# A change to a kernel

A Trainium2 kernel in raw Bass. Each change is traced through the code before it is run; then its result is given, and at the end why.

## The inputs

From the reference program:

~~~python
D_MODEL = 1024
BATCH = 1
SEQ = 512
DEPTH = 1
DEC_BATCH = 8
DEC_SEQ = 4
PAST_LEN = 256
PAGE_SIZE = 128
N_META = 16
EPS = 1e-6
D_FF = 2816
NH_M = 4
DH_M = D_MODEL // NH_M
D_M = NH_M * DH_M
CONV_W = 4
CHUNK_M = 64
NH_D = 8
DH_D = D_MODEL // (2 * NH_D)
DK_D = 2 * DH_D
DV_D = 2 * DH_D
D_D = NH_D * DV_D
ROT_DIM = DH_D // 4
ROPE_THETA = 500000.0
Q_BLOCK = 128
IN_WIDTHS = (D_M, D_M, NH_M, NH_M, NH_D * DK_D, NH_D * DK_D, D_D, D_MODEL, D_MODEL)
N_IN = sum(IN_WIDTHS)
kernel_name = "mlstm_diffattn_gated_hybrid_step"
~~~

The reference program's inputs, by name, type and shape:

~~~text
x_prompt: float32 [1, 512, 1024]
x_sample: float32 [8, 4, 1024]
cache_k: float32 [1, 20, 128, 8, 128]
cache_v: float32 [1, 20, 128, 8, 128]
page_table: int32 [8, 2]
state_C: float32 [1, 8, 4, 256, 256]
state_n: float32 [1, 8, 4, 256]
state_m: float32 [1, 8, 4]
state_conv: float32 [1, 8, 3, 1024]
meta_tokens: float32 [16, 1024]
ffn1_norm: float32 [1, 1024]
ffn1_w_gate: float32 [1, 1024, 2816]
ffn1_w_up: float32 [1, 1024, 2816]
ffn1_w_down: float32 [1, 2816, 1024]
mix_norm: float32 [1, 1024]
w_in: float32 [1, 1024, 7176]
conv_w: float32 [1, 4, 1024]
conv_b: float32 [1, 1024]
w_mq: float32 [1, 4, 256, 256]
w_mk: float32 [1, 4, 256, 256]
w_mv: float32 [1, 4, 256, 256]
b_igate: float32 [1, 4]
b_fgate: float32 [1, 4]
mlstm_norm: float32 [1, 4, 256]
lambda_q1: float32 [1, 64]
lambda_k1: float32 [1, 64]
lambda_q2: float32 [1, 64]
lambda_k2: float32 [1, 64]
subln: float32 [1, 128]
w_proj_a: float32 [1, 1024, 1024]
w_proj_b: float32 [1, 1024, 1024]
w_out: float32 [1, 1024, 1024]
ffn2_norm: float32 [1, 1024]
ffn2_w_gate: float32 [1, 1024, 2816]
ffn2_w_up: float32 [1, 1024, 2816]
ffn2_w_down: float32 [1, 2816, 1024]
final_norm: float32 [1024]
~~~

## The kernel

This version passes the check below. Parts that the changes do not touch are left out, as marked.

~~~python
from collections import namedtuple
from contextlib import ExitStack
import numpy as np
import concourse.bass as bass
from concourse import mybir
D = 1024
SEQ, NMETA, NB, DSEQ = 512, 16, 8, 4
PAST, PAGE = 256, 128
DFF = 2816
HM, DHM = 4, 256
HD, DHD = 8, 64
ROT, THETA = 16, 500000.0
EPS = 1e-6
LAMBDA_INIT = 0.2
NP_ = SEQ + NMETA
NS = NB * DSEQ
T = NP_ + NS
H2 = T // 2
DT = D // 128
# ... lines 20 to 22 left out
OFF_XM, OFF_OM, OFF_GATE = 0, D, 2 * D
OFF_QKV = 2 * D + 2 * HM
# ... lines 25 to 27 left out
BLOCKS = [(0, 128), (128, 128), (256, 128), (384, 128), (512, 16), (NP_, NS)]
# ... lines 29 to 61 left out
    half = ROT // 2
# ... lines 63 to 94 left out
def build(nc, ins, outs, const_ap):
# ... lines 96 to 100 left out
     k_sample, v_sample, C_sample, n_sample, m_sample, conv_sample) = outs
    ctx = ExitStack()
    with ctx:
        cursor = [16512]
        def at(name, shape, dt, offset=None):
            size = int(np.prod(shape[1:])) * 4
            if offset is None:
                offset = cursor[0]
                cursor[0] += (size + 31) // 32 * 32
            return nc.alloc_sbuf_tensor_at(name, shape, dt, offset=offset)
        X = at("X", [128, DT, T], f32)
        xn0 = cursor[0]
        xn_hi = at("xn_hi", [128, DT, T], f32r)
        xn_lo = at("xn_lo", [128, DT, T], f32r)
# ... lines 115 to 128 left out
        R = cursor[0]
# ... lines 130 to 144 left out
        TB4 = DT * T * 4
        RQ = R + EXT * DT * 4 + TB4
# ... lines 147 to 150 left out
        RV = RQ + 2 * TB4
        vtok = at("vtok", [128, 6, D], f32, RV)
        RW = RV + 6 * D * 4
# ... lines 154 to 159 left out
        rn = at("rn", [128, T], f32, RW + 5 * T * 4 + 1792 + 64)
# ... lines 161 to 200 left out
        qkv = at("qkv", [128, 3 * DT, T], f32, R)
        assert R + 3 * TB4 <= RQ + TB4
        Pat = [at(f"Pat{i}", [128, 2, NP_], f32, R + 2 * TB4 + 2 * NP_ * 4 * i) for i in range(4)]
        q4 = at("q4", [128, HD, 32], f32, R + 2 * TB4 + 8 * NP_ * 4)
        assert 8 * NP_ * 4 + HD * 32 * 4 <= TB4
# ... lines 206 to 209 left out
        assert 1280 + 256 <= (KD - DT) * 512
        Qh = at("Qh", [128, NB, HD, 8], f32, R - 256 - 3 * T * 4 + 4 * (PAST + NS) * 4)
        Qall = Qh.rearrange("p b h k -> p (b h k)")
        assert 4 * (PAST + NS) * 4 + NB * HD * 8 * 4 <= 3 * T * 4
        own_k = small2[:, 0:HD * NS].rearrange("p (h s) -> p h s", h=HD)
        osb = at("osb", [128, D], f32, R + 3 * TB4 - D * 4)
        pages = [at(f"pages{i}", [128, 2, D], f32, slots + 8 * D * i) for i in range(3)]
        pages += [at(f"pages{i + 3}", [128, 2, D], f32, R + TB4 + TB4 // 2 * i) for i in range(2)]
        PB = len(pages)
# ... lines 219 to 226 stand in the diff
        Psm = at("Psm", [128, 2, 2, PAST + NS], f32, RW + 1024)
        SM_END = 1024 + 4 * (PAST + NS) * 4
        KT4 = 4 * (PAST + NS) * 4
        KT = [[at(f"KT{b}{i}", [128, 4, PAST + NS], f32, o) for i, o in enumerate(where)] for b, where in
              enumerate(((slots + 24576, slots + 24576 + KT4), (R - 256 - 3 * T * 4, RW + SM_END)))]
        assert slots + 24576 + 2 * KT4 <= slots_end and KT4 <= 3 * T * 4 and SM_END + KT4 <= 5 * T * 4
        o_hi = at("o_hi", [128, DT, T], f32r, R + TB4)
        o_lo = at("o_lo", [128, DT, T], f32r, R + 2 * TB4)
        m_hi = at("m_hi", [128, DT, T], f32r, RQ + TB4)
        m_lo = at("m_lo", [128, DT, T], f32r, RV)
        assert RW + 5 * T * 4 + 1792 + 64 + T * 4 <= REND
        assert R + 2 * FT * T * 4 <= REND
# ... lines 239 to 266 left out
        ps = ctx.enter_context(nc.psum_tensor("ps", [128, 8, 512], f32))
# ... lines 268 to 301 left out
        ring_full, ring_act, ring_dve = sem("ring_full"), sem("ring_act"), sem("ring_dve")
        evac = [sem(f"evac{s}") for s in range(2)]
        tile_hi, tile_lo, om_prod = sem("tile_hi"), sem("tile_lo"), sem("om_prod")
        act_step, dve_step = sem("act_step"), sem("dve_step")
# ... lines 306 to 313 left out
        def feed_forward(tag, c0):
            wg, wu, wd = (ins[f"ffn{tag}_{x}"][0] for x in ("w_gate", "w_up", "w_down"))
# ... lines 316 to 319 left out
        up1, down1 = feed_forward(1, 0)
        up2, down2 = feed_forward(2, NMETA)
        p_xm = two_tiles("xm", DT // 2, win, OFF_XM)
        p_om = two_tiles("om", DT // 2, win, OFF_OM, NMETA)
        p_q = two_tiles("q", DT // 2, win, OFF_QKV, NMETA)
        p_k = two_tiles("k", DT // 2, win, OFF_QKV + D)
        p_v = two_tiles("v", DT // 2, win, OFF_QKV + 2 * D)
# ... lines 327 to 333 stand in the diff
            n = 0 if p in (up1, up2) else p.n
            p.before, panels = panels, panels + n
            p.ev0, evs = evs, evs + (n // 2 if p in (down1, down2) else n)
            p.lo0, los = los, los + {up1: 1, up2: 1, p_om: 2, p_b: 2}.get(p, 0) * p.n
            p.hi0, his = his, his + (p.n if p in (up1, up2, p_b) else 0)
            p.g0, gates = gates, gates + (p.n if p in (p_a, p_b) else 0)
            p.next = order[i + 1] if i + 1 < len(order) else None
        def late(p):
            return p in (p_om, p_b, up2)
        def load(sp, p, j, s):
            col = j * p.width + p.col[s]
            if not isinstance(j, int):
                col = sp.snap(col)
            sp.wait_ge(lo_done[s], j + p.before)
            sp.dma_start(raw[s][:, 0:p.nk, :], panel(p.w[s], p.row[s], p.nk, col)).then_inc(loaded[s], 16)
        def split_hi(act, p, j, s):
            act.wait_ge(loaded[s], (j + p.before) * 16)
            act.wait_ge(mm_done[s], j + p.before)
            act.activation(w_hi[s][:, 0:p.nk, :], raw[s][:, 0:p.nk, :], ACT.Copy).then_inc(hi_done[s], 1)
# ... lines 353 to 356 left out
        def first_product(pe, p, r, s, ks):
            pe.wait_ge(evac[s], p.ev0)
# ... lines 359 to 368 left out
        def product(pe, p, j, s, bank, x_hi, x_lo, k0=0, first=True, last=True, tiles=None, tile_at=None, rest=None, at=None):
            pe.wait_ge(lo_done[s], j + (p.before + 1))
            for half in range(2):
                cols = slice(p.c0 + half * p.half, p.c0 + (half + 1) * p.half)
                for k in range(p.nk):
                    if tiles is not None and half == 0:
                        pe.wait_ge(tiles, k + 1 if tile_at is None else tile_at(k0 + k))
                    if rest is not None and half == 1 and k == 0:
                        pe.wait_ge(tiles, rest)
                    for a, (w, x) in enumerate(((w_hi, x_hi), (w_hi, x_lo), (w_lo, x_hi))):
                        i = at(k0 + k) if at is not None and x is h_hi else k0 + k
                        mm = pe.matmul(ps[:, bank + half, 0:p.half], w[s][:, k, :], x[:, i, cols],
                                       start=first and k == 0 and a == 0,
                                       stop=last and k == p.nk - 1 and a == 2)
            mm.then_inc(mm_done[s], 1)
        def two(bank, p=up1):
            return ps[:, bank:bank + 2, 0:p.half]
        def tok(t, p=up1):
            return t[:, p.c0:].rearrange("p (b n) -> p b n", b=2)
        def dyn(t, j, p=up1):
            return t[:, bass.ds(j, 1), p.c0:].rearrange("p o (b n) -> p (o b) n", b=2)
        def loop(eng, p, body, step=1, first=0):
            n = p.n // step
            with eng.Fori(first, n - 1) as j:
                body(j, p, j + 1)
            body(n - 1, *((p.next, 0) if p.next is not None and not late(p.next) else (None, 0)))
        STAGES = ["load", "project", "states", "heads", "om", "a_qkv", "sample"]
        def begin(eng, name):
            for s in (pe_stage, act_stage, dve_stage):
                eng.wait_ge(s, STAGES.index(name))
        def end(eng, s):
# ... lines 400 to 405 stand in the diff
                   + [("q", 0), ("q", 1)] + [("kt", i) for i in range(4)] + [("q", 2), ("q", 3)]
                   + [("kt", 4), ("kt", 5)] + [("q", i) for i in range(4, DT)])
# ... lines 408 to 414 stand in the diff
            first_job[key] = len(jobs)
            jobs += who
        def ring_bank(n):
            return 2 * (n % 4)
# ... lines 419 to 430 left out
        def ring_done(eng, n):
            eng.wait_ge(ring_act if jobs[n] == "a" else ring_dve, jobs[:n + 1].count(jobs[n]))
# ... lines 433 to 435 left out
        def ring_wait(eng, n):
            eng.wait_ge(ring_full, n + 1)
# ... lines 438 to 442 left out
        def wide(bank, rows_, cols):
            return ps[0:rows_, bank:bank + 2, :].rearrange("p b n -> p (b n)")[:, 0:cols]
# ... lines 445 to 453 left out
        st_k = sem("st_k")
# ... lines 455 to 484 left out
        in_rot, rot_zero = [sem(f"in_rot{i}") for i in range(3)], Again(ones_ready, 1)
        rot_ready, q4_ready, s_full, max_ready, e_ready = (sem("rot_ready"), sem("q4_ready"), sem("s_full"),
# ... lines 487 to 490 left out
        own_ready = Again(lam_row, 1)
# ... lines 492 to 531 left out
        t2 = [tA, tB]
        FILLS = ("nT", "nf", "nn0", "nn1")
        C_PARTS = ((0,), (1,), (2,), (3, 4))
        HBLOCKS = BLOCKS[0:4] + [(512, TAIL)]
# ... lines 536 to 549 left out
        def v_at(g):
            return [(h, g - step(h, 0)) for h in range(1, HD) if -1 <= g - step(h, 0) <= 2]
# ... lines 552 to 564 left out
        def _(sp):
# ... lines 566 to 636 left out
            for s in range(2):
                sp.wait_ge(lo_done[s], p_xm.before + p_xm.n)
            sp.dma_start(mlw[:, 0, :, :], ins["w_mv"][0].rearrange("h (k p) n -> p (h k) n", p=128)).then_inc(in_mv, 16)
            for s in range(2):
                sp.wait_ge(mm_done[s], p_xm.before + p_xm.n)
# ... lines 642 to 650 left out
            sp.wait_ge(ring_full, pj("v", 5) + 1)
# ... lines 652 to 656 left out
            sp.wait_ge(ring_full, pj("k", DT - 1) + 1)
            for n in range(4, 8):
                load_state(n)
            sp.wait_ge(ring_full, pj("q", DT - 1) + 1)
# ... lines 661 to 703 left out
            for s in range(2):
                load(sp, p_om, 0, s)
            load_max(2)
            load_m(1)
            load_max(3)
            load_m(2)
            load_m(3)
            stream(p_om, 1)
# ... lines 712 to 742 stand in the diff
                more(sp, vtok_ready, h0 + n_)
                for i, (t0, n) in enumerate(BLOCKS):
                    dst = v_prompt[0, 0, t0:t0 + n] if i < 5 else v_sample[0].rearrange("b t h d -> (b t) h d")
                    sp.dma_start(dst[:, h0:h0 + n_, :].rearrange("t h d -> t (h d)"),
                                 vtok[0:n, i, 128 * h0:128 * (h0 + n_)]).then_inc(stored, 16)
            def page(b, g):
                return bass.ds(sp.value_load(page_sb[0:1, 2 * b + g:2 * b + g + 1], min_val=0, max_val=N_POOL - 1), 1)
            for h in range(4, HD - 1):
                load(sp, p_v, h // 2, h % 2)
            for i, (is_v, b) in enumerate(PAGES):
                if i == 1:
                    store_v(0)
                    load(sp, p_v, HD // 2 - 1, 1)
                    for s in range(2):
                        sp.wait_ge(lo_done[s], p_v.before + p_v.n)
                if i == 2:
                    sp.wait_ge(mm_done[0], p_v.before + p_v.n)
                if i == 3:
                    store_v(1)
                    sp.wait_ge(mm_done[1], p_v.before + p_v.n)
                if i == 4:
                    store_v(2)
                if i == 14:
                    for s in range(2):
                        sp.dma_start(b_raw[s][:, :, :], panel(p_b.w[s], 0, DT, p_b.col[s])).then_inc(loaded[s], 16)
# ... lines 768 to 794 left out
        def _(pe):
            def transpose(out, in_, k):
                return pe.transpose(out, in_, con[0:k, C_ID:C_ID + k])
            def transpose8(n, in_of, nt, k=128):
                for i in range(DT):
                    mm = transpose(ps[0:nt, ring_bank(n) + i // 4, 128 * (i % 4):128 * (i % 4) + 128], in_of(i), k)
                mm.then_inc(ring_full, 1)
# ... lines 802 to 807 left out
            def first(p, r):
# ... lines 809 to 811 left out
            def up(p):
                def body(j, _q, _jn):
                    pe.wait_ge(evac[0], j + p.ev0)
                    product(pe, p, j, 0, 0, xn_hi, xn_lo)
                    pe.wait_ge(evac[1], j + p.ev0)
                    product(pe, p, j, 1, 2, xn_hi, xn_lo)
                loop(pe, p, body, first=1)
            def down_tile(p, u, j, e, tiles=None, at=None):
                at_ = None if tiles is None else lambda k: u.lo0 + k + 1
                pe.wait_ge(evac[e], j + p.ev0)
# ... lines 822 to 853 left out
            def end_12(p, turn):
                k = DT // 2 - 1
                token(turn, "l3", k)
                seventh(p, a11, 0, 0, (k,), first=True).then_inc(product7, 1)
                seventh(p, a12, 2, 2, (k,), first=True).then_inc(product7, 1)
# ... lines 859 to 886 left out
            def strassen(p, turn):
# ... lines 888 to 898 left out
                else:
                    after(pe, lo7, SPLIT7, turn, "g", F)
                    after(pe, norm7, NORM7, turn, "n", 0)
                    seventh(p, a11, 0, 0, first=True).then_inc(product7, 1)
                    after(pe, hidden7, HIDDEN7, turn, "h", 0)
                    seventh(p, a12, 2, 2, first=True).then_inc(product7, 1)
# ... lines 905 to 913 left out
                for j in range(F + 1, FT):
# ... lines 915 to 920 left out
                    seventh(p, a11, 0, c, first=True).then_inc(product7, 1)
# ... lines 922 to 925 left out
                    seventh(p, a12, 2, c + 2, first=True).then_inc(product7, 1)
# ... lines 927 to 1000 left out
            def pair(p, xs_, first=0, bank=0):
                def body(j, _q, _jn):
                    for s in range(2):
                        pe.wait_ge(evac[s], j + p.ev0)
                        product(pe, p, j, s, bank + 2 * s, *xs_[s])
                loop(pe, p, body, first=first)
            xn = (xn_hi, xn_lo)
# ... lines 1008 to 1099 left out
            def gate_cols():
# ... lines 1101 to 1116 left out
                mm.then_inc(ring_full, 1)
            def query_key(kind, i):
# ... lines 1119 to 1125 left out
                mm.then_inc(ring_full, 1)
            def key_rows(blk):
# ... lines 1128 to 1136 left out
                mm.then_inc(ring_full, 1)
# ... lines 1138 to 1250 left out
            def scores(h):
                def score(out, blk, q0, nq):
                    t0, nt = HBLOCKS[blk]
# ... lines 1254 to 1308 left out
            pe.wait_ge(evac[0], p_om.ev0)
            product(pe, p_om, 0, 0, 0, xn_hi, xn_lo)
            pe.wait_ge(hm_ready, 2 * HM)
            pe.wait_ge(evac[1], p_om.ev0)
            product(pe, p_om, 0, 1, 2, xn_hi, xn_lo)
# ... lines 1314 to 1316 left out
            pair(p_om, (xn, xn), first=1)
            end(pe, pe_stage)
            pe.wait_ge(evac[0], p_a.ev0)
            product(pe, p_a, 0, 0, 0, xn_hi, xn_lo)
# ... lines 1321 to 1328 stand in the diff
                    if h >= 1:
                        more(pe, vtok_ready, h)
                cols = slice(half * H2, half * H2 + H2)
                for k in range(k0, k1):
                    for a, (w, x) in enumerate(((w_hi, xn_hi), (w_hi, xn_lo), (w_lo, xn_hi))):
                        mm = pe.matmul(ps[:, 6 + half, 0:H2], w[h % 2][:, k, :], x[:, k, cols],
                                       start=k == 0 and a == 0, stop=k == DT - 1 and a == 2)
                if half == 1 and k1 == DT:
# ... lines 1337 to 1363 stand in the diff
                        v_rows(h)
# ... lines 1365 to 1379 stand in the diff
                        for j in range(4):
                            mm = pe.matmul(ps[32 * j:32 * j + 32, b + half, 0:264], q4[:, h + j, :],
# ... lines 1382 to 1387 stand in the diff
                    pe.matmul(ps[:, b + m, 0:nk], qkv[64 * m:64 * m + 64, h, q0:nk],
                              qkv[64 * m:64 * m + 64, DT + h, 0:nk], start=True, stop=True)
                for m in range(2):
                    mm = pe.matmul(ps[:, b + m, q0:nk], ident_m[:, :], neg_m[:, :], start=False, stop=True,
                                   skip_group_check=True)
                mm.then_inc(s_full, 1)
            def transposed(g):
                h, i = ITEMS[g]
# ... lines 1396 to 1403 stand in the diff
                        nk = BLOCKS[j][1]
                        mm = pe.matmul(ps[0:nk, 4, 64 * j:64 * j + 64], p[:, 128 * j:128 * j + nk],
                                       con[:, C_QT:C_QT + 64], start=True, stop=True)
                else:
# ... lines 1408 to 1500 left out
            def head_sum(h):
                pe.wait_ge(osq_ready, h + 1)
                if h >= 2:
                    pe.wait_ge(ring_dve, jobs.count("d") + (h if h > 2 else 1))
# ... lines 1505 to 1508 left out
                mm.then_inc(ring_full, 1)
# ... lines 1510 to 1516 left out
            for b in range(NB):
# ... lines 1518 to 1529 left out
                if b >= 1:
                    if b in (1, 3):
                        pe.wait_ge(ring_dve, jobs.count("d") + (2 if b == 1 else HD))
# ... lines 1533 to 1535 left out
            pe.wait_ge(evac[0], p_b.ev0)
            pe.wait_ge(lo_done[0], p_b.before + 1)
# ... lines 1538 to 1546 left out
            pe.matmul(ps[:, 4, 0:HD * NS], ones[:, :], ofac[:, :, NP_:T], start=True, stop=True).then_inc(ring_full, 1)
            gate_part(1, range(2, DT)).then_inc(mm_done[0], 1)
            pe.wait_ge(evac[1], p_b.ev0)
            product(pe, p_b, 0, 1, 2, o_hi, o_lo, tiles=olo_done, rest=HD + 1)
            pair(p_b, (xn, (o_hi, o_lo)), first=1)
            pe.wait_ge(evac[0], p_wo.ev0)
            pe.wait_ge(evac[1], p_wo.ev0)
            pe.wait_ge(lo_done[0], p_wo.before + 1)
            for ks in (range(DT - 1), range(DT - 1, DT)):
                for half in range(2):
                    cols = slice(p_wo.c0 + half * p_wo.half, p_wo.c0 + (half + 1) * p_wo.half)
                    for k in ks:
                        pe.wait_ge(tile_lo, p_b.lo0 + 2 * k + 2)
# ... lines 1560 to 1569 left out
        def _(act):
            def copy(out, in_, scale=1.0):
                return act.activation(out, in_, ACT.Copy, scale=scale)
# ... lines 1573 to 1579 left out
            def tile(r, i, c0=0):
                copy(xn_hi[:, i, c0:], X[:, i, c0:], scale=gcol[:, GAIN[r] + i:GAIN[r] + i + 1]).then_inc(xhi_ready, 1)
# ... lines 1582 to 1585 left out
            def rms(r, p, banks=None):
# ... lines 1587 to 1596 left out
                act.activation(rn[:, p.c0:], rn[:, p.c0:], ACT.Exp, scale=-0.5).then_inc(rn_ready, 1)
# ... lines 1598 to 1758 left out
            def plain(p):
                def body(j, q, jn):
                    prepare(q, jn, 0)
                    prepare(q, jn, 1)
                loop(act, p, body)
# ... lines 1764 to 1796 left out
            def rows_copy():
                act.wait_ge(nm_full, 1)
                copy(rn[:, 0:448].rearrange("p (b n) -> p b n", b=2), ps[:, 0:2, BC:BC + 224])
                copy(rn[:, 448:T], ps[:, 2, BC:BC + 112]).then_inc(rn_ready, 1)
            g_split(0, 0)
            act.wait_ge(ring_dve, 1)
# ... lines 1803 to 1870 left out
            def value_out(blk):
                b = ring_wait(act, pj("v", blk))
                nt = (128, 128, 128, 128, TAIL, 128)[blk]
                copy(vtok[0:nt, blk, :], wide(b, nt, D)).then_inc(ring_act, 1)
            def query_key_out(kind, i):
                b = ring_wait(act, pj(kind, i))
                copy(tok((qm if kind == "q" else km)[:, i, :]), two(b), 1.0 if kind == "q" else DHM ** -0.5).then_inc(ring_act, 1)
# ... lines 1878 to 1885 left out
            copy(cvo[:, :], wide(b, 27, D)).then_inc(ring_act, 1)
# ... lines 1887 to 1953 left out
            def om_body(j, q, jn):
                for s in range(2):
                    prepare(q, jn, s)
                    act.wait_ge(om_in, j * 2 + (s + 1))
                    act.activation(t2[s][:, NMETA:], t2[s][:, NMETA:], ACT.Sigmoid).then_inc(evac[s], 1)
                    act.wait_ge(om_prod, j * 2 + (s + 1))
                    copy(dyn(hm_hi, j * 2 + s, p_om), tok(t2[s], p_om)).then_inc(ohi_ready, 1)
            for j in range(p_om.n):
                om_body(j, *((p_om, j + 1) if j + 1 < p_om.n else (p_om.next, 0)))
                if j == 1:
                    factors(HM - 1, HM)
            end(act, act_stage)
# ... lines 1966 to 1973 stand in the diff
            def v_copy(h):
                more(act, vt_full, h + 1)
                if h == 0:
                    act.wait_ge(st_k, 16 * len(BLOCKS))
                cols = slice(128 * h, 128 * h + 128)
                copy(vtok[:, 0:4, cols], ps[:, 6, :].rearrange("p (b n) -> p b n", b=4))
                copy(vtok[0:32, 4:6, cols], ps[0:32, 7, 0:256].rearrange("p (b n) -> p b n", b=2)).then_inc(vtok_ready.sem, 1)
            for g in range(G + 5):
                if g >= 5:
# ... lines 1983 to 1991 stand in the diff
                    h, i = ITEMS[g]
                    act.wait_ge(max_ready, g + 1)
                    if g >= 4:
                        act.wait_ge(at_full, g - 3)
# ... lines 1996 to 2001 left out
                    else:
                        nk = 128 * i + 128
                        for m in range(2):
# ... lines 2005 to 2015 stand in the diff
            begin(act, "sample")
            def rows_out(r):
                act.wait_ge(sv_full, 4 * r + 4)
                if r:
                    act.wait_ge(ob_full, r)
                copy(osb[:, :], wide(6, 128, D)).then_inc(osb_ready, 1)
            def head_square(h):
                act.activation(ofac[:, h, NMETA:NP_], qkv[:, h, NMETA:NP_], ACT.Square).then_inc(osq_ready, 1)
            def head_rstd(h):
                act.wait_ge(ring_act, jobs.count("a") + 1)
                act.activation(ofac[:, h, NMETA:NP_], ofac[:, h, NMETA:NP_], ACT.Exp, scale=-0.5).then_inc(ofac_ready, 1)
            def head_hi(h):
                act.wait_ge(on_ready, h + 1)
                copy(o_hi[:, h, NMETA:NP_], qkv[:, h, NMETA:NP_]).then_inc(xhi_ready, 1)
            def first_hi(s):
                act.wait_ge(loaded[s], (p_b.before) * 16)
# ... lines 2032 to 2034 left out
            for b in range(NB):
# ... lines 2036 to 2057 left out
                if b == 3:
                    act.wait_ge(ring_dve, jobs.count("d") + HD)
                    act.activation(ofac[:, :, NMETA:NP_], ofac[:, :, NMETA:NP_], ACT.Ln, bias=con[:, C_EPS:C_EPS + 1],
                                   scale=1.0 / 128).then_inc(ring_act, 1)
# ... lines 2062 to 2069 left out
            act.activation(ofac[:, :, NP_:T], qkv[:, 0:HD, NP_:T], ACT.Square).then_inc(osq_ready, 1)
            act.wait_ge(ring_full, len(jobs) + HD + 1)
            act.activation(ofac[:, :, NP_:T], ps[:, 4, 0:HD * NS].rearrange("p (h s) -> p h s", h=HD), ACT.Ln,
                           bias=con[:, C_EPS:C_EPS + 1], scale=1.0 / 128).then_inc(ring_act, 1)
            head_hi(4)
            head_hi(5)
            act.wait_ge(ring_act, jobs.count("a") + 2)
# ... lines 2077 to 2080 left out
            copy(o_hi[:, :, NP_:T], qkv[:, 0:HD, NP_:T]).then_inc(xhi_ready, 1)
            gated(p_b, ACT.Sigmoid, m_hi)
            for j in range(DT // 2):
                for s in range(2):
# ... lines 2085 to 2089 left out
                    act.wait_ge(evac[s], j + p_wo.ev0 + 1)
# ... lines 2091 to 2143 left out
        def _(v):
# ... lines 2145 to 2158 left out
            def squares(r, i, c0=0):
                v.wait_ge(sq_ready, DT * (r - 1) + i + 1)
                if i:
                    if i >= 2:
                        v.wait_ge(acc_done, (DT - 1) * (r - 1) + i - 1)
                    v.tensor_tensor(acc[:, c0:], acc[:, c0:], sq[:, c0:], ALU.add).then_inc(acc_done, 1)
# ... lines 2165 to 2216 left out
            def sums_31(turn, j):
# ... lines 2218 to 2222 left out
                v.tensor_tensor(S31[:, 1], rawu[j % 2][:, :, 0, :], rawu[j % 2][:, :, 1, :], ALU.add).then_inc(sum7, 1)
            def sum_2(turn, j):
                after(v, sum7, SUM7, turn, "s31", j)
                v.tensor_tensor(S2[:, :, :], S31[:, 1], rawg[:, :, 0, :], ALU.add).then_inc(sum7, 1)
# ... lines 2227 to 2340 left out
            def down(p, r, each):
                def add(j, e):
# ... lines 2343 to 2433 left out
            for j in range(p_xm.n):
                for s in range(2):
# ... lines 2436 to 2443 left out
                    v.wait_ge(evac[s], j + p_xm.ev0 + 1)
# ... lines 2445 to 2461 left out
            v.tensor_tensor(tok(r[4]), ps[0:4, 4:6, 0:H2], tok(rn[0:4, :]), ALU.mult).then_inc(gates_read, 1)
            v.tensor_tensor(tok(r[0]), ps[32:36, 4:6, 0:H2], tok(rn[32:36, :]), ALU.mult).then_inc(gates_read, 1)
# ... lines 2464 to 2506 left out
            v.tensor_copy(small2[:, 80:208], ps[:, bank + 1, 0:128]).then_inc(ring_dve, 1)
            ring_done(v, pj("g", 0))
            for blk, (t0, nt) in enumerate(BLOCKS):
# ... lines 2510 to 2513 left out
                v.tensor_tensor(ktok[0:nt, blk, :].rearrange("p (h d) -> p h d", h=HM),
                                wide(bank, nt, D).rearrange("p (h d) -> p h d", h=HM),
                                acol[0:nt, blk, 1, :].unsqueeze(2).to_broadcast([nt, HM, DHM]),
                                ALU.mult).then_inc(ring_dve, 1)
# ... lines 2518 to 2537 left out
            for n in range(8):
                if n >= 1:
                    pick_q(n - 1)
                for m in range(4 * n, 4 * n + 4):
# ... lines 2542 to 2544 left out
                    v.scalar_tensor_tensor(st, st, wbc[:, h, DSEQ * b + DSEQ - 1:DSEQ * b + DSEQ], ps[:, 2 + m % 4, :],
                                           ALU.mult, ALU.add).then_inc(c_new, 1)
# ... lines 2547 to 2562 left out
                if n in (2, 3):
                    v.wait_ge(fill_full, n + 1)
                    c = ns_[:, 512 * (n - 2):512 * (n - 2) + 512]
                    v.tensor_tensor(c, c, ps[0:NB, 7, :], ALU.add).then_inc(fill_done, 1)
# ... lines 2567 to 2580 left out
            def weighted(h, n):
                blk = max(n - 1, 0)
                t0, nt = HBLOCKS[blk]
# ... lines 2584 to 2587 left out
            def add_inter(h):
                v.wait_ge(hm_ready, 2 * h + 2)
                q = qm[:, 2 * h:2 * h + 2, NP_:T]
                v.tensor_tensor(q, q, inter[:, 2 * h:2 * h + 2, :], ALU.add).then_inc(inter_in, 1)
# ... lines 2592 to 2594 left out
            def mean_square(h, bank):
                v.wait_ge(ssh_full, h + 1)
                v.scalar_tensor_tensor(tok(fac4[:, h, :]), two(bank), 1.0 / DHM, tok(rstd[:, :]),
                                       ALU.mult, ALU.add).then_inc(u_ready, 1)
# ... lines 2599 to 2623 left out
            def om_body(j, q, jn):
                for s in range(2):
                    v.wait_ge(mm_done[s], j + (p_om.before + 1))
                    v.wait_ge(ohi_ready, j * 2 + s)
                    o = tok(t2[s], p_om)
                    v.tensor_tensor(o, two(2 * s, p_om), tok(rn, p_om), ALU.mult).then_inc(om_in, 1)
                    prepare(q, jn, s)
                    v.wait_ge(evac[s], j + (p_om.ev0 + 1))
# ... lines 2632 to 2634 left out
                    v.tensor_tensor(o, o, dyn(fac4, j, p_om), ALU.mult).then_inc(om_prod, 1)
# ... lines 2636 to 2644 left out
            def a_body(j, q, jn):
                v.wait_ge(mm_done[0], j + (p_a.before + 1))
                v.wait_ge(evac[1], j + p_a.ev0)
                v.tensor_tensor(tok(tA, p_a), two(0, p_a), tok(rn, p_a), ALU.mult).then_inc(g_in, 1)
                prepare(q, jn, 0)
                v.wait_ge(evac[0], j + (p_a.ev0 + 1))
                v.wait_ge(mm_done[1], j + (p_a.before + 1))
                v.tensor_tensor(dyn(M, j, p_a), two(2, p_a), tok(tA, p_a), ALU.mult).then_inc(evac[1], 1)
                prepare(q, jn, 1)
            loop(v, p_a, a_body)
            v.wait_ge(mm_done[1], p_a.before + p_a.n)
            v.memset(qkv[:, 0:DT, 0:NMETA], 0.0)
# ... lines 2657 to 2690 stand in the diff
                    more(v, vt_full, h - 1)
                v.tensor_tensor(tok(t2[h % 2]), two(6), tok(rn), ALU.mult).then_inc(evac[h % 2], 1)
            v_out(0)
            def combine(g):
# ... lines 2695 to 2706 left out
                v.scalar_tensor_tensor(p[:, 0, 0:nk], p[:, 0, 0:nk], rinv[:, c:c + 1], p[:, 1, 0:nk],
                                       ALU.mult, ALU.add).then_inc(a_ready, 1)
            for g, (h, i) in enumerate(ITEMS):
                for h_, n in v_at(g):
# ... lines 2711 to 2718 left out
                else:
                    link(v.tensor_tensor(ps[:, b + 1, 248:264], ps[:, b + 1, 248:264], con[:, C_Q:C_Q + 16], ALU.add))
                    v.tensor_reduce(rowmax[:, c:c + 1], ps[:, b:b + 2, 0:264], AX.XY, ALU.max,
                                    negate=True).then_inc(max_ready, 1)
                if g == 0:
                    v.memset(q4[64:128, :, 0:16], 0.0)
                    v.memset(q4[0:64, :, 16:32], 0.0)
                    for m in range(2):
                        c_ = v.tensor_copy(q4[64 * m:64 * m + 64, :, 16 * m:16 * m + 16],
                                           qkv[64 * m:64 * m + 64, 0:HD, 512:NP_])
# ... lines 2729 to 2739 stand in the diff
            end(v, dve_stage)
            begin(v, "sample")
            v.memset(AT3[:, :, :, :], 0.0)
            for b in range(2):
                for i in range(2):
                    c = v.tensor_copy(KT[b][i][:, :, PAST:PAST + NS], own_k[:, 4 * i:4 * i + 4, :])
            v.drain().then_inc(qh_ready, 1)
            def back_out(r):
                v.wait_ge(ob_full, r + 1)
                for h in range(HD):
                    c0 = 128 * (h % 2) + 32 * (h // 2) + 4 * h
                    src = wide(6, 128, D).rearrange("p (b k) -> p b k", b=4)[:, :, c0:c0 + 4]
                    c = v.tensor_copy(qkv[:, h, NP_ + 16 * r:NP_ + 16 * r + 16].rearrange("p (b t) -> p b t", t=DSEQ), src)
# ... lines 2753 to 2760 left out
            def head_raw(h):
                v.wait_ge(ring_full, len(jobs) + h + 1)
                v.tensor_copy(ofac[:, h, NMETA:NP_], ps[:, OSUM[h], :]).then_inc(ring_dve, 1)
# ... lines 2764 to 2771 left out
            def first_lo(s):
                v.wait_ge(hi_done[s], p_b.before)
# ... lines 2774 to 2820 left out
            for q in range(2):
                v.wait_ge(lo_done[q], p_b.before + 1)
# ... lines 2823 to 2832 left out
            def b_body(j, q, jn):
                v.wait_ge(mm_done[0], j + (p_b.before + 1))
                v.tensor_tensor(tok(tA, p_b), two(0, p_b), tok(rn, p_b), ALU.mult).then_inc(g_in, 1)
                prepare(q, jn, 0)
                v.wait_ge(evac[0], j + (p_b.ev0 + 1))
                v.wait_ge(mm_done[1], j + (p_b.before + 1))
                v.wait_ge(tile_lo, j * 2 + p_b.lo0)
                v.tensor_tensor(tok(tB, p_b), two(2, p_b), tok(tA, p_b), ALU.mult).then_inc(tile_lo, 1)
                v.wait_ge(tile_lo, j * 2 + (p_b.lo0 + 1))
                v.tensor_tensor(tok(tB, p_b), tok(tB, p_b), dyn(M, j, p_b), ALU.add).then_inc(evac[1], 1)
                prepare(q, jn, 1)
                v.wait_ge(tile_hi, j + (p_b.hi0 + 1))
# ... lines 2845 to 2847 left out
            for j in range(DT // 2):
                for s in range(2):
                    v.wait_ge(mm_done[s], j + p_wo.before + 1)
                    x = dyn(X, j * 2 + s, p_wo)
                    v.tensor_tensor(x, two(4 + 2 * s, p_wo), x, ALU.add).then_inc(evac[s], 1)
# ... lines 2853 to 2872 left out
            def rows_y(i):
                v.wait_ge(yt_full, i + 1)
                v.tensor_copy(ytok[:, :, 128 * i:128 * i + 128],
                              wide(4 + 2 * (i % 2), 128, 640).rearrange("p (t n) -> p t n", n=128)).then_inc(yt_done, 1)
# ... lines 2877 to 2880 left out
            def last_parts():
                for part, (c0, n, rows_) in enumerate(LAST):
                    o, x = tB[:, c0:c0 + n], X[:, DT - 1, c0:c0 + n]
                    v.wait_ge(mm_done[part], down2.before + DT)
                    v.tensor_tensor(o, ps[:, 2 + part, 0:n], rh[:, c0:c0 + n], ALU.mult).then_inc(evac[1], 1)
                    v.wait_ge(evac[1], down2.ev0 + DT // 2 + part)
                    v.tensor_tensor(x, x, o, ALU.add).then_inc(x_ready, 1)
                    if part == 0:
                        rows_y(DT - 2)
                    t0, nt = rows_[0], len(rows_)
# ... lines 2891 to 2903 left out
                    v.tensor_scalar(ytok[:, t0, :], ytok[:, t0, :], r5[:, t0:t0 + 1], None, ALU.mult).then_inc(y_dve, 1)
# ... lines 2905 to 2907 left out
        def _(pool):
# ... lines 2909 to 2937 left out
~~~

## The check

Each version is built for the chip and then run in the instruction-level simulator with its race detector on. The run must end, and the outputs must be finite and agree with the reference within bounds. A version can fail by a data race, a semaphore race, a deadlock, NaN or inf, wrong values, a read of memory that it has not written, or a refusal by the build. The simulator fills memory that was never written with NaN and refuses most reads of bytes that still belong to an earlier tile. The race detector takes semaphore waits and drains, with what follows from them, as order. Queue order serves between TensorE's matmuls and transposes, except in the row-tile case below; on another engine it does not order a compute instruction's write after an earlier compute instruction's read, whatever the distance. It also counts as data races, when nothing orders them, two engines on one PSUM bank and 32-partition quadrant, reads included; two matmuls from different row tiles of one tiling mode into one bank and quadrant; and two Pool instructions in which different Q7 cores both read or both write the same 16 partitions, the cores being counted from each operand's start partition. A wait on an engine's compute instruction covers its earlier compute instructions. Most reads of SBUF or PSUM bytes last written under another tensor's name are refused, padding included.

## Change 1, to the kernel above

~~~diff
--- before.py
+++ after.py
@@ -219,8 +219,7 @@
         assert 8 * D <= TB4 // 2
         b_raw = [at(f"b_raw{s}", [128, DT, 128], f32, R + 2 * TB4 + 4096 * s) for s in range(2)]
         assert 8192 <= 8 * NP_ * 4
-        xrot = at("xrot", [128, 3, T], f32, RV)
-        assert RV + 3 * T * 4 <= RW
+        xrot = at("xrot", [128, 3, T], f32, R + 2 * TB4)
         trig = at("trig", [128, 2, T], f32, RW)
         AT = at("AT", [128, 5, NP_], f32, RW)
         AT3 = at("AT3", [128, 2, 3, NS], f32, RW)
@@ -327,7 +326,7 @@
         p_wo = two_tiles("wo", DT // 2, ins["w_out"][0], 0, NMETA)
         p_a = Phase("pa", DT, DT, (win, ins["w_proj_a"][0]), 128, (OFF_GA, 0), c0=NMETA)
         p_b = Phase("pb", DT, DT, (win, ins["w_proj_b"][0]), 128, (OFF_GB, 0), c0=NMETA)
-        order = [up1, down1, p_xm, p_om, p_a, p_q, p_k, p_v, p_b, p_wo, up2, down2]
+        order = [up1, down1, p_xm, p_om, p_a, p_k, p_q, p_v, p_b, p_wo, up2, down2]
         panels = evs = los = 1
         his = gates = 0
         for i, p in enumerate(order):
@@ -400,6 +399,9 @@
             eng.drain().then_inc(s, 1)
         def kr(i):
             return first_job["rotary"] + i
+        KROWS = {2: (0, 1), 3: (2,), 4: (3,), 5: (4,), 6: (5,)}
+        def rotated(n):
+            return (p_k, n, DT + n) if n < DT else (p_q, n - DT, n - DT)
         def krows_bank(i):
             return 4 + 2 * (i % 2)
         PROJECT = ([("v", i) for i in range(6)] + [("cv", 0), ("g", 0)] + [("k", i) for i in range(DT)]
@@ -408,7 +410,7 @@
         RING = {
             "load": ["d"],
             "project": [{"v": "a", "cv": "a", "g": "d", "k": "a", "kt": "d", "q": "a"}[kind] for kind, _ in PROJECT],
-            "rotary": ["d", "a"] * 3,
+            "rotary": ["a"] * 6,
         }
         jobs, first_job = [], {}
         for key, who in RING.items():
@@ -712,31 +714,35 @@
             stream_short(p_a)
             sp.wait_ge(num_full, HM)
             sp.dma_start(trig[:, :, :], const_ap[:, C_COS:C_ALL].rearrange("p (c t) -> p c t", c=2)).then_inc(in_mv, 16)
-            def exchange(i):
-                first, t = (p_q, i) if i < DT else (p_k, i - DT)
-                sp.wait_ge(evac[t % 2], first.ev0 + t // 2 + 1)
-                if i == 0:
+            def exchange(n):
+                p, t, i = rotated(n)
+                sp.wait_ge(evac[t % 2], p.ev0 + t // 2 + 1)
+                if n == 0:
                     more(sp, rot_zero, 1)
-                if i >= 3:
-                    sp.wait_ge(rot_ready, i - 2)
+                if n >= 3:
+                    sp.wait_ge(rot_ready, n - 2)
                 half = ROT // 2
                 for base in (0, 64):
                     for to, fro in ((base, base + half), (base + half, base)):
-                        sp.dma_start(xrot[to:to + half, i % 3, :], qkv[fro:fro + half, i, :]).then_inc(in_rot[i % 3], 16)
+                        sp.dma_start(xrot[to:to + half, n % 3, :], qkv[fro:fro + half, i, :]).then_inc(in_rot[n % 3], 16)
+            def store_k(i):
+                t0, n = BLOCKS[i]
+                ring_done(sp, kr(i))
+                dst = k_prompt[0, 0, t0:t0 + n] if i < 5 else k_sample[0].rearrange("b t h d -> (b t) h d")
+                sp.dma_start(dst.rearrange("t h d -> t (h d)"), vtok[0:n, i, :]).then_inc(st_k, 16)
             for n in range(2 * DT):
-                t = n % DT
-                load(sp, p_q if n < DT else p_k, t // 2, t % 2)
+                p, t, _ = rotated(n)
+                load(sp, p, t // 2, t % 2)
                 if n >= 2:
                     exchange(n - 2)
+                if n >= DT + 4:
+                    store_k(n - DT - 4)
             for h in range(2):
                 load(sp, p_v, 0, h)
                 exchange(2 * DT - 2 + h)
+                store_k(4 + h)
             for h in range(2, 4):
                 load(sp, p_v, h // 2, h % 2)
-            for i, (t0, n) in enumerate(BLOCKS):
-                ring_done(sp, kr(i))
-                dst = k_prompt[0, 0, t0:t0 + n] if i < 5 else k_sample[0].rearrange("b t h d -> (b t) h d")
-                sp.dma_start(dst.rearrange("t h d -> t (h d)"), vtok[0:n, i, :]).then_inc(st_k, 16)
             sp.wait_ge(in_vecs, 16 * 9)
             def store_v(part):
                 h0, n_ = V_STORES[part]
@@ -1321,8 +1327,22 @@
             pe.wait_ge(evac[1], p_a.ev0)
             product(pe, p_a, 0, 1, 2, hm_hi, hm_lo, tiles=tile_lo, tile_at=lambda k: p_om.lo0 + k + 1)
             pair(p_a, (xn, (hm_hi, hm_lo)), first=1)
-            pair(p_q, (xn, xn))
             pair(p_k, (xn, xn))
+            def k_rows(i):
+                t0, nt = BLOCKS[i]
+                b = krows_bank(i)
+                if i == 0:
+                    pe.wait_ge(rot_ready, DT)
+                if i >= 2:
+                    ring_done(pe, kr(i - 2))
+                for f in range(DT):
+                    mm = transpose(ps[0:nt, b + f // 4, 128 * (f % 4):128 * (f % 4) + 128], qkv[:, DT + f, t0:t0 + nt], 128)
+                mm.then_inc(ring_full, 1)
+            for t in range(DT):
+                pe.wait_ge(evac[t % 2], t // 2 + p_q.ev0)
+                product(pe, p_q, t // 2, t % 2, 2 * (t % 2), xn_hi, xn_lo)
+                for i in KROWS.get(t, ()):
+                    k_rows(i)
             def v_part(h, half, k0, k1):
                 if half == 0 and k0 == 0:
                     pe.wait_ge(lo_done[h % 2], p_v.before + h // 2 + 1)
@@ -1337,27 +1357,12 @@
                     mm.then_inc(mm_done[h % 2], 1)
             def v_rows(h):
                 pe.wait_ge(evac[h % 2], p_v.ev0 + h // 2 + 1)
-                if h == 0:
-                    ring_done(pe, kr(5))
                 for blk, (t0, nt) in enumerate(BLOCKS):
                     c0 = 128 * (blk % 4)
                     mm = transpose(ps[0:nt, 6 + blk // 4, c0:c0 + 128], t2[h % 2][:, t0:t0 + nt], 128)
                 mm.then_inc(vt_full.sem, 1)
-            def k_rows(i):
-                t0, nt = BLOCKS[i]
-                b = krows_bank(i)
-                if i >= 2:
-                    ring_done(pe, kr(i - 2))
-                elif i == 1:
-                    pe.wait_ge(evac[0], p_v.ev0 + 1)
-                for f in range(DT):
-                    mm = transpose(ps[0:nt, b + f // 4, 128 * (f % 4):128 * (f % 4) + 128], qkv[:, DT + f, t0:t0 + nt], 128)
-                mm.then_inc(ring_full, 1)
             def between(g):
-                if g < 3:
-                    k_rows(2 * g)
-                    k_rows(2 * g + 1)
-                if g == 3:
+                if g == 1:
                     v_rows(0)
                 for h, n in v_at(g):
                     if n == 2:
@@ -1365,15 +1370,17 @@
                         continue
                     for half, k0, k1 in V_PARTS[n]:
                         v_part(h, half, k0, k1)
+            ring_done(pe, kr(5))
             v_part(0, 0, 0, DT)
             v_part(0, 1, 0, DT)
-            pe.wait_ge(rot_ready, 2 * DT)
             more(pe, mask_ready, 2)
             def scores(g):
                 h, i = ITEMS[g]
                 b = 2 * (g % 2)
                 if g >= 2:
                     pe.wait_ge(e_ready, g - 1)
+                else:
+                    pe.wait_ge(evac[g], p_v.ev0)
                 if i == 4:
                     pe.wait_ge(q4_ready, 1)
                     for half in range(2):
@@ -1382,6 +1389,8 @@
                                            qkv[:, DT + h + j, 264 * half:264 * half + 264], start=True, stop=True)
                     mm.then_inc(s_full, 1)
                     return
+                if i == 0:
+                    pe.wait_ge(rot_ready, DT + h + 1)
                 q0 = 128 * i
                 nk = q0 + 128
                 for m in range(2):
@@ -1396,8 +1405,6 @@
                 pe.wait_ge(a_ready, g + 1)
                 if g >= 1:
                     pe.wait_ge(at_ready, g)
-                else:
-                    ring_done(pe, kr(4))
                 if i == 4:
                     p = Pat[g % 4].rearrange("p m n -> p (m n)")
                     for j in range(5):
@@ -1966,8 +1973,13 @@
             begin(act, "a_qkv")
             gated(p_a, ACT.Sigmoid, None)
             act.wait_ge(mm_done[1], p_a.before + p_a.n)
-            plain(p_q)
             plain(p_k)
+            for t in range(DT):
+                split_hi(act, *((p_q, t // 2 + 1) if t + 2 < DT else (p_v, 0)), t % 2)
+                for i in KROWS.get(t, ()):
+                    nt = BLOCKS[i][1]
+                    act.wait_ge(ring_full, kr(i) + 1)
+                    copy(vtok[0:nt, i, :], wide(krows_bank(i), nt, D)).then_inc(ring_act, 1)
             copy(ident_m[:, :], ident).then_inc(mask_ready.sem, 1)
             copy(neg_m[:, :], con[:, C_NEG:C_NEG + 128]).then_inc(mask_ready.sem, 1)
             act.activation(small[0:1, 60:61], con[0:1, 0:1], ACT.Exp)
@@ -1983,9 +1995,9 @@
                     o_copy(g - 5)
                 if 3 <= g < G + 3:
                     at_copy(g - 3)
-                if g == 4:
+                if g == 1:
                     v_copy(0)
-                for h, n in v_at(g - 1):
+                for h, n in v_at(g):
                     if n == 2:
                         v_copy(h)
                 if g < G:
@@ -2005,11 +2017,6 @@
                             e = act.activation(Pat[g % 4][:, m, 0:nk], ps[:, b + m, 0:nk], ACT.Exp,
                                                bias=rowmax[:, c + m:c + m + 1], accum_out=rowsum[:, c + m:c + m + 1])
                     e.then_inc(e_ready, 1)
-                if g < 3:
-                    i = 2 * g + 1
-                    nt = BLOCKS[i][1]
-                    act.wait_ge(ring_full, kr(i) + 1)
-                    copy(vtok[0:nt, i, :], wide(krows_bank(i), nt, D)).then_inc(ring_act, 1)
                 for h in split_at(g):
                     split_hi(act, p_v, h // 2, h % 2)
             end(act, act_stage)
@@ -2657,34 +2664,35 @@
             v.memset(xrot[:, :, :], 0.0).then_inc(rot_zero.sem, 1)
             v.wait_ge(in_mv, 32)
             cos, sin = trig[:, 0, :], trig[:, 1, :]
-            def rope(i):
-                v.wait_ge(in_rot[i % 3], 64 * (i // 3 + 1))
-                v.tensor_tensor(t2[i % 2][:, :], xrot[:, i % 3, :], sin, ALU.mult)
+            def rope(n):
+                _, _, i = rotated(n)
+                v.wait_ge(in_rot[n % 3], 64 * (n // 3 + 1))
+                v.tensor_tensor(t2[n % 2][:, :], xrot[:, n % 3, :], sin, ALU.mult)
                 link(v.tensor_tensor(qkv[:, i, :], qkv[:, i, :], cos, ALU.mult))
-                v.tensor_tensor(qkv[:, i, :], qkv[:, i, :], t2[i % 2][:, :], ALU.add).then_inc(rot_ready, 1)
+                v.tensor_tensor(qkv[:, i, :], qkv[:, i, :], t2[n % 2][:, :], ALU.add).then_inc(rot_ready, 1)
             def sample_queries():
                 link(v.memset(Qh[:, :, :, :], 0.0))
                 for m in range(2):
                     q = qkv[64 * m:64 * m + 64, 0:HD, NP_:T].rearrange("p h (b t) -> p b h t", t=DSEQ)
                     v.tensor_copy(Qh[64 * m:64 * m + 64, :, :, 4 * m:4 * m + 4], q)
-                v.tensor_copy(own_k, qkv[:, DT:2 * DT, NP_:T]).then_inc(own_ready.sem, 1)
             for n in range(2 * DT):
-                p, t = (p_q, n) if n < DT else (p_k, n - DT)
+                p, t, i = rotated(n)
                 j, s = t // 2, t % 2
                 v.wait_ge(mm_done[s], j + (p.before + 1))
                 if p is p_q:
-                    v.scalar_tensor_tensor(tok(qkv[:, n, :], p), two(2 * s, p), DHD ** -0.5, tok(rn, p),
+                    v.scalar_tensor_tensor(tok(qkv[:, i, :], p), two(2 * s, p), DHD ** -0.5, tok(rn, p),
                                            ALU.mult, ALU.mult).then_inc(evac[s], 1)
                 else:
-                    v.tensor_tensor(tok(qkv[:, n, :]), two(2 * s), tok(rn), ALU.mult).then_inc(evac[s], 1)
+                    v.tensor_tensor(tok(qkv[:, i, :]), two(2 * s), tok(rn), ALU.mult).then_inc(evac[s], 1)
                 if j + 1 < p.n:
                     split_lo(v, p, j + 1, s)
                 else:
                     split_lo(v, p.next, 0, s)
                 if n >= 1:
                     rope(n - 1)
+            v.wait_ge(rot_ready, DT)
+            v.tensor_copy(own_k, qkv[:, DT:2 * DT, NP_:T]).then_inc(own_ready.sem, 1)
             rope(2 * DT - 1)
-            sample_queries()
             def v_out(h):
                 v.wait_ge(mm_done[h % 2], p_v.before + h // 2 + 1)
                 if h >= 2:
@@ -2729,11 +2737,8 @@
                     c_.then_inc(q4_ready, 1)
                 if g >= 1:
                     combine(g - 1)
-                if g < 3:
-                    i_ = 2 * g
-                    nt = BLOCKS[i_][1]
-                    v.wait_ge(ring_full, kr(i_) + 1)
-                    v.tensor_copy(vtok[0:nt, i_, :], wide(krows_bank(i_), nt, D)).then_inc(ring_dve, 1)
+                if g == 2:
+                    sample_queries()
                 for h_ in split_at(g):
                     split_lo(v, p_v, h_ // 2, h_ % 2)
             combine(G - 1)
~~~

### Trace

1. Hunks in order.
   - `xrot` moves from RV to `R + 2 * TB4`, and its assert goes.
   - `order` puts p_k before p_q.
   - KROWS and `rotated(n)` are new.
   - RING "rotary" becomes six "a" jobs.
   - SP: `exchange(n)` takes keys first, and `store_k` is interleaved with the loads.
   - PE: `k_rows` sits inside the p_q loop (banks 4-7). `v_rows(0)` moves to g == 1. The `rot_ready` 2*DT wait becomes DT, plus DT+h+1 in `scores`. Waits on evac and kr(5) are added.
   - ACT: p_q splits are unrolled with all six key copies to vtok. `v_copy(0)` is at g == 1, and the others move one trip earlier.
   - DVE: rope uses the new indices, `own_k` is copied before the last rope, and `sample_queries` runs at g == 2. The key copies go.

2. Space for xrot. T = 560 and TB4 = 8*560*4 = 17920. xrot takes 3*560*4 = 6720 bytes, inside the third part of qkv, whose printed uses stop at tile 2*DT. Pat0 covers bytes 0-4223 and Pat1 4224-8447 of the same area; q4 starts at 16896 and is clear. Can ACT write Pat0 while xrot is live? ACT waits `max_ready, g + 1`. Max 0 follows `rope(2 * DT - 1)` on DVE, and each rope waited for its `in_rot` count. The wait orders Pat after xrot. b_raw loads at page 14, much later. The first xrot write is the DVE memset after the wait for p_a's `mm_done[1]`; SP waits on `rot_zero` before its DMA.

3. vtok is now written during p_q, and RV no longer holds xrot. Its extent is 6*1024*4 = 24576, exactly up to RW, so trig and rn are untouched. Each ACT copy follows `ring_full`, which PE raises after p_a and p_k. The other tenants of RV in this stage are not printed.

4. Phase counters. `before`, `ev0` and `next` are computed from `order`, so p_k.next is p_q and p_q.next is p_v. `plain(p_k)` prepares q tiles 0 and 1. The ACT loop then gives t=0: (p_q,1,s0); t=5: (p_q,3,s1); t=6, 7: (p_v,0). DVE does the same through `p.next`. These agree.

5. Deadlock over SP, PE, ACT and DVE?
   - k_rows(0) follows q tile 2 and waits `rot_ready` 8, that is rope(7) in DVE trip n=8. It needs exchange(7), issued at SP n=9.
   - store_k(0) at n=12 follows load of q4 and exchange(10). ACT t=2 needs q4 loaded and the q2 product done, then copies 0 and 1.
   - n=13: load q5 needs the split of q3 (DVE trip 9). exchange(11) needs evac of q3, whose product follows k_rows(1).
   - n=14: exchange(12) needs q4, after k_rows(2), which needs kr(0) done at ACT t=2. store_k(2) needs ACT t=3, with q5 loaded at n=13.
   - Last: store_k(4) needs ACT t=5 with q7 loaded at n=15. exchange(15) needs q7, after k_rows(5), which needs kr(3) at t=4. store_k(5) needs t=6 with the first v panel, already loaded.
   
   No trip waits on a later one.

6. xrot slots. exchange(n) waits `rot_ready, n - 2`, so rope(n-3) has read the slot. rope(n) waits 64*(n//3+1), four DMAs of 16 per use: full totals, as the Trainium skill's DMA page asks. These counts close.

7. Banks. q products and their evacuation use 0-3; k_rows uses 4/5 and 6/7. k_rows(2) waits for kr(0), and so on to k_rows(5) on kr(3). `ring_done(pe, kr(5))` precedes `v_part(0)` in 6/7 and covers kr(4), so `transposed(0)` in bank 4 is safe without the removed wait. scores(0) and scores(1) wait `evac[g], p_v.ev0`, so q6 and q7 have left banks 0-3. The Trainium skill's PSUM page makes bank and quadrant the unit, and no two engines meet in one.

8. Ring totals. All six jobs increment `ring_act`; later waits use `jobs.count("a")`, `jobs.count("d")` and `len(jobs)`, which follow the new list. `st_k` still totals 96 before `v_copy(0)` overwrites vtok.

9. The weakened wait. PE waited 2*DT before any score; now an item with i == 0 waits DT+h+1. Do other items read an unrotated head? Scores from g=2 wait `e_ready` 1, which follows max 0, after all ropes. Only g=0 and g=1 depend on ITEMS, whose definition is left out. If it begins (0,0), (0,1), head 0 is covered by rope 8. An i=4 item waits `q4_ready`.

10. Does DVE lose order that it took through that wait? `v_out(0)` writes t2[0], last read by rope(14); the link in rope(15) covers that. `v_out(1)` writes t2[1], read by rope(15): its product waits `vtok_ready` 1, from `v_copy(0)` on ACT after `max_ready` 1, which covers rope(15). The q4 copy at g=0 reads tile 7 from rope(15) with no wait shown; `v_out(0)`, the maximum and two memsets lie between. The Trainium skill's Vector page reports stale reads for consecutive operations and says that one intervening operation removes them. A write after a read is not involved. Some risk remains in how the detector judges it.

11. Moved `sample_queries`. At g=2 the score wait carries `e_ready` 1, hence all ropes. Qh had to survive the v trips before, so its later start narrows its life; `qh_ready` after the drain still covers it. `own_k` waits `rot_ready` 8, the last key rope.

12. `v_copy` earlier. ACT at g=1 waits `vt_full` 1 from `between(1)` before raising `e_ready` 2, which scores(3) needs. A cycle arises only if scores(3) comes before `between(1)`; the PE driver loop is left out. `v_rows(0)` itself needs only `v_out(0)`, before the DVE loop. Nothing printed forms a cycle.

13. The riskiest new access is the early score and q4 read against the last rope. `rot_ready, DT + h + 1` closes the PE side, and the intervening DVE operations separate the q4 copy. xrot under Pat is closed by `max_ready`. With counters and banks consistent, the forecast is a pass, with doubt over the q4 read and the unseen PE loop.

Verdict before the run: it passes the check (chance of passing: 70 in 100).

### Result

The version failed with a data race.

~~~text
RaceCondition: Single-core race (core 0)
READ(qkv_113) without proper synchronization with prior op WRITE(qkv_113) which is DVE instruction #865, but this READ is only synchronized with DVE instructions through #864.
Prior Instruction I-16974 : DVE TensorTensor wait:S[dve_step]>=96 out=[dt.float32@qkv_113_set+3920:[[13440, 128], [1, 560]]] in=[dt.float32@qkv_113_set+3920:[[13440, 128], [1, 560]], dt.float32@tB_62_set:[[560, 128], [1, 560]]] op=AluOpType.add  update:S[rot_ready]++1
Current Instruction I-16981 : DVE TensorCopy out=[dt.float32@q4_118_set:[[256, 64], [32, 8], [1, 16]]] in=[dt.float32@qkv_113_set+512:[[13440, 64], [560, 8], [1, 16]]] 
~~~

## Trying a fix

Step 10 found it. DVE #865 is `rope(15)`'s last add, writing `qkv` tile 7 (offset 3920 = 7*560); the q4 copy, I-16981, is synchronized only through #864. The repair waits for `rot_ready` 16; placed after the last rope, it also covers `sample_queries` and `v_out`.

~~~diff
--- before.py
+++ after.py
@@ -2694,4 +2694,5 @@
             v.tensor_copy(own_k, qkv[:, DT:2 * DT, NP_:T]).then_inc(own_ready.sem, 1)
             rope(2 * DT - 1)
+            v.wait_ge(rot_ready, 2 * DT)
             def v_out(h):
                 v.wait_ge(mm_done[h % 2], p_v.before + h // 2 + 1)
~~~

The sixteen ropes raise `rot_ready` to 16 on DVE itself, and the last one precedes the new wait, so it cannot form a cycle. It orders both halves of the q4 copy, the later query copy and the reuse of `t2`. No count or space changes. The doubt is a second fault hidden until now: the earlier `v_copy` against the left-out PE loop, or left-out tenants of the moved buffers. Chance of passing: 77 in 100.

The patched version passed the check.

The run confirms that one wait for `rot_ready` 16 clears the reported race, and it showed no second fault; the patched version was not run on a chip. The wait cures the fault and keeps all of the change. It stands earlier than the q4 copy needs. `sample_queries` did not need it: the linked `memset` in front of its copies already orders the last add before them. The `t2` reuse was ordered too, as step 10 found.

## Why change 1 failed

By the check's rule, waits and drains are order, and between compute instructions queue order serves only TensorE's matmuls and transposes, except in the row-tile case. Before the change the last rope wrote a key tile, and `sample_queries()` with its linked memset directly followed it.

On a chip, likely only the checker objects: the Vector page says same-engine reads after writes need a semaphore, but measured that one intervening operation removes the stale read.

The trace in hindsight. Step 10 reached the pair, "The q4 copy at g=0 reads tile 7 from rope(15) with no wait shown", and then leaned on the Vector page's intervening operation. Step 13 turned this into closure: "the intervening DVE operations separate the q4 copy". That measurement concerns silicon and gives no order in the check.

The printed lines were enough to suspect this. Lines 2711 to 2718, which could have held a covering wait, are left out, and the message settles that none covers the add: `rotated(15)` gives `(p_q, 7, 7)`, the add follows the `link` inside `rope`, and the diff deletes `pe.wait_ge(rot_ready, 2 * DT)` and moves `sample_queries()` to `g == 2`. Step 9 tested the weakened PE wait only for PE's own reads; step 10 rightly asked about the order that DVE took through it. That order presumably came back through DVE's wait for `s_full`, which is in left-out lines; for head 0 the PE wait now asks for 9 ropes, not 16. The slot counts of step 6 hold.

To carry over. When a change reorders producers, moves a linked instruction or weakens a wait on another engine, recheck every later same-engine read of their output, outside TensorE, for a wait or drain that covers the write, directly or through another engine. Intervening operations that nothing waits on do not count as order for the race detector.
